# A change to a kernel

A Trainium2 kernel in raw Bass. Each change is traced through the code before it is run; then its result is given, and at the end why.

## The inputs

From the reference program:

~~~python
D_MODEL = 1024
BATCH = 1
SEQ = 256
DEPTH = 2
HEAD_DIM = 64
ROT_DIM = HEAD_DIM // 4
ROPE_THETA = 500000.0
EPS = 1e-6
Q_BLOCK = 128
A_HEADS = 4
IDX_HEADS = 8
IDX_DIM = 64
INDEX_TOPK = 256
B_HEADS = 4
MOBA_BLOCK = 256
MOBA_TOPK = 3
MOBA_Q_CHUNK = 16
C_HEADS = 4
C_VDIM = 2 * HEAD_DIM
D_FF = 2816
WIDTH_A = A_HEADS * HEAD_DIM
WIDTH_B = B_HEADS * HEAD_DIM
WIDTH_C = C_HEADS * C_VDIM
MIX_WIDTH = WIDTH_A + WIDTH_B + WIDTH_C
IN_SPLITS = (A_HEADS * HEAD_DIM, HEAD_DIM, HEAD_DIM, IDX_HEADS * IDX_DIM, IDX_DIM, IDX_HEADS,
             B_HEADS * HEAD_DIM, B_HEADS * HEAD_DIM, B_HEADS * HEAD_DIM,
             C_HEADS * 2 * HEAD_DIM, C_HEADS * 2 * HEAD_DIM, C_HEADS * C_VDIM,
             D_MODEL, D_MODEL, D_MODEL)
IN_WIDTH = sum(IN_SPLITS)
SSD_EXPAND = 2
SSD_D_INNER = SSD_EXPAND * D_MODEL
SSD_HEAD_DIM = 64
SSD_HEADS = SSD_D_INNER // SSD_HEAD_DIM
SSD_GROUPS = 4
SSD_HPG = SSD_HEADS // SSD_GROUPS
SSD_STATE = 128
SSD_CONV = 4
SSD_CHUNK = 128
def setup_inputs(seed=0):
    out = dict(first_inputs(seed))
    for name, value in second_inputs(seed + 1).items():
        if name != "x":
            out[name + "_2"] = value
    return out
def setup_inputs(seed=0):
    import zlib
    import numpy as np
    out = dict(_drawn_inputs(seed))
    spreads = {}
    factors = {'diff_subln_g': 3.215,
     'ln_ffn1_2': 5.673,
     'ln_mix_2': 3.231,
     'conv_b_2': 4.037,
     'ssd_norm_2': 19.364,
     'q_lora_norm_2': 8.0,
     'kv_lora_norm_2': 8.0,
     'q_norm_2': 8.0,
     'k_norm_2': 8.0,
     'ln_ffn2_2': 6.806,
     'd_skip_2': 8.0}
    for name, (base, spread) in spreads.items():
        noise = np.random.default_rng([zlib.crc32(name.encode()), seed]).standard_normal(out[name].shape)
        drawn = base * np.exp(spread * noise) if base else spread * noise
        out[name] = __import__('jax').numpy.asarray(drawn.astype(out[name].dtype))
    for name, factor in factors.items():
        out[name] = (out[name] * factor).astype(out[name].dtype)
    return out
~~~

## The kernel

This version passes the check below. Parts that the changes do not touch are left out, as marked.

~~~python
import concourse.bass as bass
from concourse import mybir
import numpy as np
import contextlib
F32 = mybir.dt.float32
F32R = mybir.dt.float32r
I32 = mybir.dt.int32
ALU = mybir.AluOpType
ACT = mybir.ActivationFunctionType
AX = mybir.AxisListType
T, DM, DF = 256, 1024, 2816
NP = DF // 256
NS, NR = 3, 3
# ... lines 14 to 19 left out
CUT = {0: 4, 1: 2}
# ... lines 21 to 37 stand in the diff
for _l in range(2):
    PHASES += [("ffn", _l, 2), ("mix2", _l, 0), ("ffn", _l, 3)]
# ... lines 40 to 52 left out
    def then_inc(self, sem, n):
        return self
class Lane:
# ... lines 56 to 59 left out
    def done(self, *name):
        self.n += 1
        if name:
            assert self.eng is not None or name not in self.names, name
            self.names[name] = self.n
        return self.sem, 1
    def also(self, *name):
        self.names[name] = self.n
    def last(self):
        return self.sem, self.n
    def wait_ge(self, sem, n):
        if self.held.get(id(sem), 0) < n:
            self.held[id(sem)] = n
            if self.eng is not None:
                self.eng.wait_ge(sem, n)
    def matmul(self, o, l, r, start, stop):
        return self.eng.matmul(o, l, r, start=start, stop=stop) if self.eng else Said()
    def transpose(self, o, v, ident):
        return self.eng.transpose(o, v, ident) if self.eng else Said()
    def activation(self, o, v, f, **kw):
        return self.eng.activation(o, v, f, **kw) if self.eng else Said()
    def tensor_tensor(self, o, a, b, op):
        return self.eng.tensor_tensor(o, a, b, op) if self.eng else Said()
    def tensor_scalar(self, o, a, s1, s2, op0, op1=None):
# ... lines 84 to 86 left out
    def stt(self, o, a, s, b, op0, op1):
        return self.eng.scalar_tensor_tensor(out=o, in0=a, scalar=s, in1=b, op0=op0, op1=op1) if self.eng else Said()
# ... lines 89 to 99 left out
    def max(self, o, v):
        return self.eng.max(o, v) if self.eng else Said()
    def match_replace(self, o, m, v, x):
        return self.eng.match_replace(o, m, v, x) if self.eng else Said()
    def dma_start(self, o, v):
        return self.eng.dma_start(o, v) if self.eng else Said()
class Task:
    def __init__(self, what, key, banks=(), bufs=()):
        self.what, self.key, self.banks, self.bufs = what, key, banks, bufs
class Steps:
    def __init__(self, n):
        self.before, self.after = [[] for _ in range(n)], [[] for _ in range(n)]
        self.asked = []
# ... lines 113 to 120 stand in the diff
                t.banks = tuple((n + i) % 4 for i in range(m))
                n += m
        return self
# ... lines 124 to 128 left out
FT_AT = (23, 1)
# ... lines 130 to 138 stand in the diff
    add(2, 1, "qi")
    add(3, 1, "tr", ("qi", 0), 1)
    add(3, 1, "tr", ("qi", 2), 1)
# ... lines 142 to 161 left out
    for kind, x, s, nm, tn, av in HEADS1:
        k = 1 if kind == "c" else 2
        pt = tuple((m + i) % 3 for i in range(k))
        before = [key for key, _ in had][-2:-1]
        last = [key for key, own in had if set(own) & set(pt)][-1:]
# ... lines 167 to 178 left out
    for h in range(4):
# ... lines 180 to 186 stand in the diff
    add(2, 0, "ev", "cq")
# ... lines 188 to 202 left out
    at = {}
    for s, (kind, j) in enumerate(mix2_tiles()):
# ... lines 205 to 251 left out
    for kind, j in MIX2:
# ... lines 253 to 256 left out
    last, n, out = {b: -1 for b in range(4, 8)}, 0, {}
    order = [("cq", 0), ("dkv", 0)]
    for kind, j in MIX2:
        order += [(kind, 2 * j), (kind, 2 * j + 1)] if kind == "ukv" else [(kind, j)]
    for key in order:
        if key[0] in ("xbc", "z"):
# ... lines 263 to 271 left out
def build(nc, I, consts, out, phases=PHASES):
# ... lines 273 to 276 left out
    def sb(name, shape, dt, off=None):
        size = (int(np.prod(shape[1:])) * mybir.dt.size(dt) + 31) // 32 * 32
        if off is None:
            off = where[0]
            where[0] += size
        return nc.alloc_sbuf_tensor_at(name, shape, dt, offset=1152 + off)
    PE, SC, VE, GP, SP = (Lane(sem(n)) for n in ("pe_done", "act_done", "dve_done", "pool_done", "sp_done"))
    known = {}
    def at(*name):
        return known[name] if known else (PE.sem, 1)
    ST = sb("ST", [128, NS, 2048], F32)
    WH = sb("WH", [128, NR, 2048], F32R)
    WL = sb("WL", [128, NR, 2048], F32R)
    XHL = sb("XHL", [128, 8, 2, T], F32R)
    XH, XL = XHL[:, :, 0, :], XHL[:, :, 1, :]
    X = sb("X", [128, 2, DM], F32)
    R2 = where[0]
    RH = sb("RH", [128, 16, T], F32R)
    RL = sb("RL", [128, 16, T], F32R)
    C = sb("C", [128, NCONST], F32)
    GC = sb("GC", [128, 4, 128], F32)
    RBC = sb("RBC", [128, T], F32)
    SM = sb("SM", [128, 320], F32)
# ... lines 300 to 302 left out
    ARENA = where[0]
    PS = ctx.enter_context(nc.psum_tensor("PS", [128, 8, 512], F32))
    def ar(name, shape, off, dt=F32):
        return sb(name, shape, dt, ARENA + off)
# ... lines 307 to 311 left out
    SS, SD, RR, RH2 = SM[:, 0:2], SM[:, 2:4], SM[:, 4:6], SM[:, 6:8]
    EPSC, HALFPI, SUBG, LE, GKQ = SM[:, 8:9], SM[:, 9:10], SM[:, 10:12], SM[:, 12:16], SM[:, 16:18]
    col = [18]
# ... lines 315 to 327 stand in the diff
    SQ = ar("SQ", [128, 2, 512], 32768)
    T1, T2 = ar("T1", [128, 2, 8, 16], 36864), ar("T2", [128, 2, 8, 16], 37888)
    QTA, KTA = ar("QTA", [128, 2, T], 38912), ar("KTA", [128, 1, T], 40960)
    QTB, KTB = ar("QTB", [128, 2, T], 41984), ar("KTB", [128, 2, T], 44032)
# ... lines 332 to 374 left out
    QKS, QKD, RQK, NRQ = small(32), small(32), small(32), small(16)
    SSM, RSC = small(2), small(2)
    assert col[0] <= 320
    plan, T0 = [], []
# ... lines 379 to 390 left out
        for what, i in FFN:
# ... lines 392 to 422 left out
        for kind, j in MIX2:
# ... lines 424 to 442 left out
    for kind, l, j in phases:
        T0.append(len(plan))
        if kind == "ffn":
            plan_ffn(l, j)
        elif kind == "mix1":
            plan_mix1(l)
# ... lines 449 to 457 stand in the diff
    s_st = [sem(f"st{i}_landed") for i in range(NS)]
    s_cut = {i: [sem(f"tile{i}_part{j}_landed") for j in range(n)] for i, n in CUT.items()}
    s_gain, s_x = sem("gains_landed"), [sem("x0_landed"), sem("x1_landed")]
    s_ident, s_const, s_out = sem("ident_landed"), sem("const_landed"), sem("out_stored")
# ... lines 462 to 464 left out
    landed, rounds = {}, [0] * NS
# ... lines 466 to 484 left out
    for gi, g in enumerate(groups):
# ... lines 486 to 490 left out
    NCONSTS = 16 * (1 + sum(len(g) for g in groups[1:]) + 8)
    def gcol(name, i=0):
        gi, r = rows[name]
        return GC[:, gi, r + i:r + i + 1]
    def gain(p, k):
        kind, l, j = phases[p]
# ... lines 497 to 504 left out
    OUT0 = {"mix1": 29, "mix2": 50}
# ... lines 506 to 508 left out
    TURNS = {"qi": (0, 0, 4, QTI), "ki": (1, 384, 1, KTI), "qa": (1, 0, 2, QTA), "ka": (1, 256, 1, KTA),
             "qb": (0, 0, 2, QTB), "kb": (0, 256, 2, KTB), "qc": (1, 0, 4, QTC), "kc": (0, 0, 4, KTC)}
    HEADS = {"misc": (1, 5, ((0, 4, 0), (4, 1, 1))), "qkb": (0, 8, ((0, 4, 2), (4, 4, 3))), "qc": (1, 8, ((0, 8, 4),)),
             "kc": (0, 8, ((0, 8, 5),))}
    GO = {"ffn": 33, "mix1": 33, "mix2": 54}
    def of(t):
        return slice(t * 128, (t + 1) * 128)
    def half(n):
        return slice(n * 512, (n + 1) * 512)
# ... lines 518 to 522 left out
    def x_left(p, own, h):
# ... lines 524 to 530 stand in the diff
            if b in freed:
                PE.wait_ge(*at(*freed[b]))
    def turn_x(e, p, own, h):
        src = X if not own else MG if phases[p][0] == "mix1" else M1
        for k in range(4 * h, 4 * h + 4):
            b = XBANKS[own][k]
            clear(b)
            for t in range(2):
                if own:
                    e.wait_ge(*at("m", p, t, k // 4))
                else:
                    x_ready(e, p, t, k // 4)
                m = e.transpose(PS[:, b, of(t)], src[:, t, k * 128:(k + 1) * 128], ident)
            m.then_inc(*e.done("xt", p, own, k))
            freed[b] = ("xl", p, own, k)
    def turn_gains(e, gi, b):
        clear(b)
        n = nrows[gi]
        e.transpose(PS[:, b, 0:n], ROWS[0:n, gi, :], ident[0:n, 0:n]).then_inc(*e.done("gt", gi))
        freed[b] = ("gc", gi)
    def r_row(e, p, b):
        clear(b)
        e.wait_ge(*at("rr", p))
        for t in range(2):
# ... lines 555 to 560 stand in the diff
            wh, wl = view(WH, tile), view(WL, tile)
# ... lines 562 to 589 stand in the diff
                if s == 0 and k == 3:
                    turn_x(e, p, "", 1)
                if tile in CUT:
                    e.wait_ge(*at("lo", tile, k * CUT[tile] // 8))
# ... lines 594 to 603 left out
    def wide(e, tile, hi, lo, ks, banks, first, last, cols, off=0):
        wh, wl = view(WH, tile), view(WL, tile)
# ... lines 606 to 612 left out
    def first_tile(e, p, banks, cols):
        for k in range(4):
# ... lines 615 to 617 left out
            wh, wl = view(WH, T0[p]), view(WL, T0[p])
# ... lines 619 to 624 left out
    def square_out(e, p, s):
        j = s - OUT0[phases[p][0]]
        h, n = j // 2, j % 2
        tile, banks = T0[p] + s, OBANKS[j % 2]
        wh, wl = view(WH, tile), view(WL, tile)
# ... lines 630 to 649 left out
    def tensor_qk(e, b, hh, qT, kT):
        r = slice(64 * hh, 64 * hh + 64)
        e.matmul(PS[:, b, 0:128], qT[r, 0:128], kT[r, 0:128], True, True)
        return e.matmul(PS[:, b, 128:384], qT[r, 128:256], kT[r, 0:256], True, True)
    def tensor_task1(e, p, w):
# ... lines 655 to 664 stand in the diff
            for c in range(c0, min(c0 + 2, n)):
# ... lines 666 to 668 left out
            m.then_inc(*e.done("tr", p, name, c0))
# ... lines 670 to 725 left out
            e.wait_ge(*at("lo", tile))
# ... lines 727 to 783 left out
        what, key, banks = w.what, w.key, w.banks
# ... lines 785 to 923 left out
            e.wait_ge(*at("lo", tile))
# ... lines 925 to 996 left out
    def tensor_program(e):
# ... lines 998 to 1002 left out
        for p, (kind, l, j) in enumerate(phases):
            if kind == "ffn":
                tensor_ffn(e, p)
            elif kind == "mix1":
# ... lines 1007 to 1009 left out
# ... lines 1010 to 1020 stand in the diff
        e.activation(WH[:, i, j * m:(j + 1) * m], ST[:, i, j * m:(j + 1) * m], ACT.Copy).then_inc(*e.done("hi", i, j))
    def gains_at(p):
        kind, l, j = phases[p]
        return rows["norm_g" if kind == "mix1" or kind == "ffn" and j < 2 else
                    "ln_mix" if kind == "mix2" else ("ln_ffn1", "ln_ffn2")[j - 2]][0]
    def split_x_hi(e, p, own, h):
# ... lines 1027 to 1030 left out
        for k in range(4 * h, 4 * h + 4):
            e.wait_ge(*at("xt", p, own, k))
            e.activation(XH[:, k, :], PS[:, XBANKS[own][k], 0:256], ACT.Copy,
                         scale=0.5 if own else gain(p, k)).then_inc(*e.done("xh", p, own, k))
    def rms(e, p):
        for t in range(2):
# ... lines 1037 to 1039 left out
            e.activation(JK[:, :], X[:, t, :], ACT.Square, accum_out=SS[:, t:t + 1]).then_inc(*e.done())
        e.wait_ge(*e.last())
        e.activation(SD, SS, ACT.Sqrt, bias=EPSC, scale=1.0 / DM).then_inc(*e.done("sd", p))
    def scalar_tables(e):
        e.wait_ge(*at("le"))
        e.activation(LE, LE, ACT.Exp).then_inc(*e.done("lexp"))
        for blk, (RC, RS, nf) in enumerate(((RC1, RS1, 8), (RC2, RS2, 32))):
# ... lines 1047 to 1078 stand in the diff
                    split_x_hi(e, p + 1, "", 0)
            else:
                weights_hi(e, t0 + s + 2)
# ... lines 1082 to 1093 stand in the diff
        if j == 0:
            split_x_hi(e, p, "o", 1)
        if j == 3 and p + 1 < len(phases):
            split_x_hi(e, p + 1, "", 0)
    def scalar_task1(e, p, w):
        what, key, banks = w.what, w.key, w.banks
# ... lines 1100 to 1114 left out
        elif what == "gate":
# ... lines 1116 to 1118 left out
            for t in range(2):
                e.activation(G3[:, key // 2, t, half(key % 2)], PS[:, b + t, :], ACT.Tanh,
                             scale=RH2[:, t:t + 1]).then_inc(*e.done("ev", p, key, t))
# ... lines 1122 to 1203 left out
        what, key, banks = w.what, w.key, w.banks
# ... lines 1205 to 1323 left out
        elif what in ("gate2", "gate1"):
# ... lines 1325 to 1384 left out
    def scalar_program(e):
# ... lines 1386 to 1391 left out
        for p, (kind, l, j) in enumerate(phases):
            if kind == "ffn":
                scalar_ffn(e, p)
            elif kind == "mix1":
                scalar_mix1(e, p)
            else:
                scalar_mix2(e, p)
# ... lines 1399 to 1407 stand in the diff
        c = slice(j * m, (j + 1) * m)
        e.wait_ge(*at("hi", i, j))
# ... lines 1410 to 1418 stand in the diff
            e.stt(XL[:, k, :], PS[:, XBANKS[own][k], 0:256], 0.5 if own else gain(p, k), XH[:, k, :].bitcast(F32),
                  ALU.mult, ALU.subtract).then_inc(*e.done("xl", p, own, k))
    def rms_end(e, p):
# ... lines 1422 to 1425 left out
        e.tensor_scalar(RH2, RR, 0.5, None, ALU.mult).then_inc(*e.done("rh2", p))
# ... lines 1427 to 1429 left out
        e.tensor_copy(RBC[:, :], PS[:, b, 0:256]).then_inc(*e.done("rbc", p))
    def gains_end(e, gi, b):
        e.wait_ge(*at("gt", gi))
        e.tensor_copy(GC[:, gi, 0:nrows[gi]], PS[:, b, 0:nrows[gi]]).then_inc(*e.done("gc", gi))
# ... lines 1434 to 1455 left out
    def vector_tables_end(e):
        e.wait_ge(*at("lexp"))
        for l in range(2):
            e.tensor_tensor(LNEG[:, l:l + 1], LE[:, 2 * l + 1:2 * l + 2], LE[:, 2 * l:2 * l + 1],
                            ALU.subtract).then_inc(*e.done())
        e.wait_ge(*e.last())
        for l in range(2):
            e.tensor_scalar(LNEG[:, l:l + 1], LNEG[:, l:l + 1], float(LAM0[l]), None, ALU.subtract).then_inc(*e.done("lam", l))
        for blk, (RC, RS, nf) in enumerate(((RC1, RS1, 8), (RC2, RS2, 32))):
            e.wait_ge(*at("cos", blk))
            e.tensor_scalar(RS[:, :, 0:nf], RS[:, :, nf:2 * nf], -1.0, None, ALU.mult).then_inc(*e.done())
# ... lines 1467 to 1526 stand in the diff
        h4 = U[u][:, :, 0:nh * 64].rearrange("p t (h d) -> p t h d", d=64)
        e.wait_ge(*at("hr", p, key))
        e.tensor_tensor(h4, h4, HR[:, 0:2 * nh].rearrange("p (t h) -> p t h", t=2).unsqueeze(3).to_broadcast([128, 2, nh, 64]),
                        ALU.mult).then_inc(*e.done("hmul", p, key))
        e.wait_ge(s_const, NCONSTS)
# ... lines 1532 to 1536 left out
    def rope1(e, p, u, h0, n):
# ... lines 1538 to 1540 left out
        e.wait_ge(*at("rope_tables", 0))
# ... lines 1542 to 1546 left out
        e.tensor_tensor(h4, a, b, ALU.add).then_inc(*e.done())
# ... lines 1548 to 1556 stand in the diff
                e.tensor_scalar(GC[:, 1 + i, 0:120], GC[:, 1 + i, 0:120], 0.5, None, ALU.mult).then_inc(*e.done())
                e.tensor_scalar(SUBG[:, i:i + 1], gcol("subln", i), float(1.0 - LAM0[i]), None, ALU.mult).then_inc(*e.done())
            e.also("gains")
        elif what == "ev":
            j, name = key
            b, cols = (4, 6)[j % 2] + 1, M1COLS[name]
            e.wait_ge(*at("tile", T0[p] + (1, 3, 5, 6, 8, 10, 12)[j]))
# ... lines 1564 to 1660 left out
        elif what == "ft":
            c = 4 + key
            e.wait_ge(*at("oh", p, c))
            e.stt(RL[:, c, :], PS[:, banks[0], 0:256], SUBG[:, l:l + 1], RH[:, c, :].bitcast(F32), ALU.mult,
                  ALU.subtract).then_inc(*e.done("ol", p, c))
# ... lines 1666 to 1676 stand in the diff
            residual(e, p, 0, 1, 2)
# ... lines 1678 to 1684 stand in the diff
                vector_tail(e, p, s)
                continue
            for w in MIX1S.before[s]:
                vector_task1(e, p, w)
            if s == 0:
# ... lines 1690 to 1696 stand in the diff
# ... lines 1697 to 1752 left out
        what, key, banks = w.what, w.key, w.banks
# ... lines 1754 to 1961 left out
    def vector_mix2(e, p):
        for s in range(54):
# ... lines 1964 to 1973 left out
            if s == 0:
# ... lines 1975 to 1981 stand in the diff
                vector_task2(e, p, w)
            if s in (45, 49):
                n = (s - 45) // 4
                for t in range(2):
                    v = G1[:, t, half(n)]
                    e.wait_ge(*at("tile", T0[p] + s))
                    e.wait_ge(*at("gate1", p, n, t))
                    e.stt(v, v, 1.0, PS[:, 4 + 2 * n + t, :], ALU.add, ALU.mult).then_inc(*e.done("g", p, t, n))
# ... lines 1990 to 1992 left out
    def vector_program(e):
# ... lines 1994 to 2000 left out
        for p, (kind, l, j) in enumerate(phases):
            if kind == "ffn":
                vector_ffn(e, p)
            elif kind == "mix1":
# ... lines 2005 to 2013 stand in the diff
            e.wait_ge(*at("ev", p, "qi", 1))
            rope1(e, p, 0, 0, 8)
            e.also("rope", p, "qi")
# ... lines 2017 to 2023 left out
        elif what == "hm":
            u, nh, _ = HEADS[key]
# ... lines 2026 to 2037 left out
    def pool_mix1(e, p):
        for s in range(33):
# ... lines 2040 to 2046 stand in the diff
            if s == 26:
                for n in range(2):
                    for t in range(2):
                        e.wait_ge(*at("g", p, 1, t, n))
                        e.tensor_tensor(MG[:, t, half(n)], MG[:, t, half(n)], G3[:, 1, t, half(n)],
                                        ALU.add).then_inc(*e.done("m1", p, t, n))
    def pool_task2(e, p, w):
        what, key = w.what, w.key
# ... lines 2055 to 2103 left out
        elif what == "gated":
# ... lines 2105 to 2111 left out
                e.tensor_tensor(SQS[:, :, :], SQS[:, :, :], SQT[:, :, :], ALU.add).then_inc(*e.done("sqs", p, key))
# ... lines 2113 to 2133 stand in the diff
                pool_mix2(e, p)
    def load_tile(e, i):
        k, cols, pieces = plan[i]
# ... lines 2137 to 2142 stand in the diff
    def load_part(e, i, j):
        k, cols, pieces = plan[i]
# ... lines 2145 to 2158 left out
        for gi in range(1, 4):
# ... lines 2160 to 2163 left out
        l, what = j // 4, j % 4
# ... lines 2165 to 2194 left out
    def sync_program(e):
# ... lines 2196 to 2205 left out
        for i in range(NS, NT):
            load_tile(e, i)
            for j in range(2 * (i - NS), 2 * (i - NS) + 2):
                if j < NCONSTS // 16:
# ... lines 2210 to 2225 stand in the diff
        lane.begin(None)
        program(lane)
    for lane, _ in programs:
        known.update({name: (lane.sem, n) for name, n in lane.names.items()})
    with ctx:
        with nc.Block() as block:
            @block.sync
            def _(e):
# ... lines 2234 to 2236 left out
            def _(e):
# ... lines 2238 to 2240 left out
            def _(e):
# ... lines 2242 to 2244 left out
            def _(e):
# ... lines 2246 to 2248 left out
            def _(e):
# ... lines 2250 to 2274 left out
~~~

## The check

Each version is built for the chip and then run in the instruction-level simulator with its race detector on. The run must end, and the outputs must be finite and agree with the reference within bounds. A version can fail by a data race, a semaphore race, a deadlock, NaN or inf, wrong values, a read of memory that it has not written, or a refusal by the build. The simulator fills memory that was never written with NaN and refuses most reads of bytes that still belong to an earlier tile.

## Change 1, to the kernel above

~~~diff
--- before.py
+++ after.py
@@ -21,17 +21,18 @@
 PIECES = {"ident": (0, 128), "cmask": (128, 384), "tri": (512, 128), "sel": (640, 32), "inv1": (672, 8),
           "inv2": (680, 32), "ones": (712, 128)}
 NCONST = 840
-FFN = [("g", 0), ("u", 0), ("g", 1), ("u", 1)]
-for _i in range(2, NP):
-    FFN += [("g", _i), ("u", _i), ("d", _i - 2)]
-FFN += [("d", NP - 2), ("d", NP - 1)]
+FFN = [(_w, _i) for _i in range(NP) for _w in ("g", "u")] + [("d", _i) for _i in range(NP)]
 UP_AT = {i: FFN.index(("u", i)) for i in range(NP)}
 GATE_AT = {i: FFN.index(("g", i)) for i in range(NP)}
+DOWN = 2 * NP
+HIDDEN_AT = [max(UP_AT[i] + 1, 3) for i in range(NP - 1)] + [UP_AT[NP - 1] + 2]
+PRODUCTS = (("m1", 0, "q", 1, 0), ("m2", 2, "q", 3, 1), ("m3", 6, "q", 2, 3), ("m6", 5, "t", 2, 6), ("m5", 3, "t", 0, 4),
+            ("m7", 4, "t", 1, 5), ("m4", 1, "t", 3, 2))
+MBANK = {_n: _b for _n, _, _, _, _b in PRODUCTS}
 MIX2 = [("xbc", 0), ("uq", 0), ("gate2", 0), ("uq", 1), ("uq", 2), ("ukv", 0), ("uq", 3), ("ukv", 1), ("xbc", 1),
         ("xbc", 2), ("gate2", 1), ("xbc", 3), ("xbc", 4), ("xbc", 5), ("xbc", 6), ("xbc", 7), ("xbc", 8), ("xbc", 9),
         ("xbc", 10), ("xbc", 11), ("mla", 0), ("mla", 1), ("z", 0), ("z", 1), ("z", 2), ("gate1", 0), ("z", 3),
         ("gate1", 1), ("z", 4), ("z", 5), ("z", 6), ("z", 7)]
-FFN_POOL, MIX1_POOL, MIX2_POOL = (), (), ()
 PHASES = []
 for _l in range(2):
     PHASES += [("ffn", _l, 0), ("mix1", _l, 0), ("ffn", _l, 1)]
@@ -113,8 +114,7 @@
     def add(self, step, where, what, key=None, nbanks=0, bufs=()):
         t = Task(what, key, nbanks, bufs)
         (self.before if where == 0 else self.after)[step].append(t)
-    def close(self):
-        n = 0
+    def close(self, n=0):
         for s in range(len(self.before)):
             for t in self.before[s] + self.after[s]:
                 m = t.banks
@@ -130,9 +130,6 @@
 def mix1_steps():
     S = Steps(33)
     add = S.add
-    add(0, 0, "setup", 1, 1)
-    add(0, 1, "setup", 2, 1)
-    add(1, 0, "setup", 3, 1)
     add(1, 1, "gains")
     for j, (s, name) in enumerate(((2, "qi"), (4, "misc"), (6, "qkb"), (7, "vb"), (9, "qc"), (11, "kc"), (13, "vc"))):
         add(s, 0, "ev", (j, name))
@@ -180,7 +177,7 @@
         add(*FT_AT, "ft", h, 1)
     for j in range(6):
         add(15 + 2 * j, 0, "gate", j)
-    return S.close()
+    return S.close(3)
 def mix2_steps():
     S = Steps(54)
     add = S.add
@@ -315,13 +312,19 @@
     def small(n):
         col[0] += n
         return SM[:, col[0] - n:col[0]]
-    ROWS, LP, LQ = ar("ROWS", [128, 4, 128], 0), ar("LP", [128, 2, 4, 64], 20480), ar("LQ", [128, 4, 64], 24576)
-    POS, POF = ar("POS", [128, 4], 28672, I32), ar("POF", [128, 4], 28704)
-    ANG = [ar("ANG0", [128, 3, 2, 8], 28736), ar("ANG1", [128, 3, 2, 32], 28992)]
-    GS, US = ar("GS", [128, 2, 2, T], 2048), ar("US", [128, 2, 2, T], 2048 + 4096)
-    GB, UB = ar("GB", [128, 2, T], 32768), ar("UB", [128, 2, T], 32768 + 2048)
-    HB = RH[:, :, :].rearrange("p (a b) t -> p a b t", b=2)
-    HL = RL[:, :, :].rearrange("p (a b) t -> p a b t", b=2)
+    ROWS, LP, LQ = ar("ROWS", [128, 4, 128], 0), ar("LP", [128, 2, 4, 64], 8192), ar("LQ", [128, 4, 64], 10240)
+    POS, POF = ar("POS", [128, 4], 11264, I32), ar("POF", [128, 4], 11296)
+    ANG = [ar("ANG0", [128, 3, 2, 8], 11328), ar("ANG1", [128, 3, 2, 32], 11520)]
+    GS, EB = ar("GS", [128, 2, T], 79872), ar("EB", [128, 2, T], 81920)
+    HPLACE = [R2 + 3584 * (8 - i) if i < 9 else ARENA + 32768 + 3584 * (10 - i) for i in range(NP)]
+    H8 = [sb(f"H8_{i}", [128, 1024], F32, a)[:, :] for i, a in enumerate(HPLACE)]
+    HL = [sb(f"HL{i}", [128, 1024], F32R, a)[:, 128:] for i, a in enumerate(HPLACE)]
+    HH = [ar(f"HH{i}", [128, 896], 40448 + 3584 * i, F32R)[:, :] for i in range(NP)]
+    TS = [ar(f"TS{i}", [128, 2048], 8192 * i)[:, :] for i in range(3)]
+    TL = [ar(f"TL{i}", [128, 2048], 8192 * i, F32R)[:, :] for i in range(3)]
+    TH = [ar("TH0", [128, 2048], 24576, F32R)[:, :]]
+    TH += [XHL[:, 4 * i:4 * i + 4].rearrange("p k a t -> p (k a t)") for i in range(2)]
+    UM = TS[2][:, 0:512]
     G3 = ar("G3", [128, 3, 2, DM], 0)
     U = [ar("U0", [128, 2, 512], 24576)[:, :, :], ar("U1", [128, 2, 512], 28672)[:, :, :]]
     MG = ar("MG", [128, 2, DM], 24576)
@@ -449,9 +452,7 @@
         else:
             plan_mix2(l)
     NT = len(plan)
-    POOLED = set()
-    for p, (kind, l, j) in enumerate(phases):
-        POOLED |= {T0[p] + s for s in {"ffn": FFN_POOL, "mix1": MIX1_POOL, "mix2": MIX2_POOL}[kind]}
+    SUMMED = {T0[p] + DOWN + i: (p, i) for p, (kind, _, _) in enumerate(phases) if kind == "ffn" for i in range(NP)}
     def view(W, i):
         k, cols, _ = plan[i]
         return W[:, i % NR, 0:k * cols].rearrange("p (k c) -> p k c", c=cols)
@@ -524,7 +525,7 @@
         if own:
             return T0[p] + {"mix1": 24, "mix2": 41}[phases[p][0]]
         kind = phases[p - 1][0]
-        return T0[p - 1] + (UP_AT[NP - 1] if kind == "ffn" else OUT0[kind] + 1 + 2 * h)
+        return T0[p - 1] + (DOWN + NP - 1 if kind == "ffn" else OUT0[kind] + 1 + 2 * h)
     freed = {}
     def clear(*banks):
         for b in banks:
@@ -555,6 +556,21 @@
             m = e.matmul(PS[:, b, of(t)], RR[:, t:t + 1].to_broadcast([128, 128]), ident, True, True)
         m.then_inc(*e.done("rrow", p))
         freed[b] = ("rbc", p)
+    def tensor_product(e, p, i, name, a, kind, c, b):
+        tile = T0[p] + DOWN + i
+        c = slice(c * 512, (c + 1) * 512)
+        if kind == "q":
+            wh, wl = WH[:, tile % NR, c], WL[:, tile % NR, c]
+        else:
+            wh, wl = TH[i % 3][:, c], TL[i % 3][:, c]
+            e.wait_ge(*at("tl", p, i))
+        e.wait_ge(*at("hl", p, i))
+        if i == 0:
+            clear(b)
+        fh, fl = HH[i][:, of(a)], HL[i][:, of(a)]
+        e.matmul(PS[:, b, :], fh, wh, i == 0, False)
+        e.matmul(PS[:, b, :], fh, wl, False, False)
+        return e.matmul(PS[:, b, :], fl, wh, False, i == NP - 1)
     def tensor_ffn(e, p):
         for s, (what, i) in enumerate(FFN):
             tile = T0[p] + s
@@ -562,28 +578,28 @@
             if tile not in CUT:
                 e.wait_ge(*at("lo", tile))
             if what == "d":
-                last = i == NP - 1
-                e.wait_ge(*at("hl", p, i))
-                for n in range(2):
-                    for t in range(2):
-                        b = 2 * n + t
-                        if i == 0:
-                            clear(b)
-                        for k in range(2):
-                            fh, fl = HB[:, i % 4, k, of(t)], HL[:, i % 4, k, of(t)]
-                            e.matmul(PS[:, b, :], fh, wh[:, k, half(n)], i == 0 and k == 0, False)
-                            e.matmul(PS[:, b, :], fh, wl[:, k, half(n)], False, False)
-                            m = e.matmul(PS[:, b, :], fl, wh[:, k, half(n)], False, last and k == 1)
-                        if last:
-                            m.then_inc(*e.done("o", p, t, n))
-                            freed[b] = ("x", p, t, n)
-                        elif n * t:
-                            m.then_inc(*e.done("tile", tile))
-                        if last and n == 1 and t == 0 and p + 1 < len(phases):
-                            turn_x(e, p + 1, "", 0)
-                if last:
-                    e.also("tile", tile)
+                if i < NP - 2:
+                    for name, a, kind, c, b in PRODUCTS:
+                        m = tensor_product(e, p, i, name, a, kind, c, b)
+                    m.then_inc(*e.done("tile", tile))
+                elif i == NP - 2:
+                    e.wait_ge(*at("lo", tile + 1))
+                    for name, a, kind, c, b in PRODUCTS:
+                        for j in (i, i + 1):
+                            m = tensor_product(e, p, j, name, a, kind, c, b)
+                        m.then_inc(*e.done(name, p))
+                        if name == "m3":
+                            e.also("tile", tile)
+                            e.also("tile", tile + 1)
+                    freed.update({0: ("um", p), 1: ("x", p, 1, 1), 2: ("x", p, 0, 1), 3: ("x3", p), 4: ("x", p, 1, 0),
+                                  5: ("x7", p), 6: ("um", p)})
+                    if p + 1 < len(phases):
+                        turn_x(e, p + 1, "", 0)
                 continue
+            if p == 0 and s == 18:
+                e.wait_ge(s_const, NCONSTS)
+                for gi in range(1, 4):
+                    turn_gains(e, gi, gi - 1)
             b = 4 + 2 * (what == "u")
             clear(b, b + 1)
             for k in range(8):
@@ -655,10 +671,7 @@
         what, key, banks = w.what, w.key, w.banks
         first = p == 1
         clear(*banks)
-        if what == "setup" and first:
-            e.wait_ge(s_const, NCONSTS)
-            turn_gains(e, key, banks[0])
-        elif what == "tr":
+        if what == "tr":
             name, c0 = key
             u, a, n, _ = TURNS[name]
             e.wait_ge(*at("rope", p, name))
@@ -1010,11 +1023,11 @@
     def weights_hi(e, i):
         if i >= NT:
             return
-        n = plan[i][0] * plan[i][1]
+        a, n = 512 if i in SUMMED else 0, plan[i][0] * plan[i][1]
         if i >= NR:
             e.wait_ge(*at("tile", i - NR))
         e.wait_ge(*landed[i])
-        e.activation(WH[:, i % NR, 0:n], ST[:, i % NS, 0:n], ACT.Copy).then_inc(*e.done("hi", i))
+        e.activation(WH[:, i % NR, a:n], ST[:, i % NS, a:n], ACT.Copy).then_inc(*e.done("hi", i))
     def weights_hi_part(e, i, j):
         m = plan[i][0] * plan[i][1] // CUT[i]
         e.wait_ge(s_cut[i][j], 16)
@@ -1047,32 +1060,43 @@
             e.wait_ge(*at("angle", blk))
             e.activation(RS[:, :, nf:2 * nf], ANG[blk][:, 0], ACT.Sin).then_inc(*e.done("sin", blk))
             e.activation(RC[:, :, 0:nf], ANG[blk][:, 2], ACT.Sin, scale=-1.0, bias=HALFPI).then_inc(*e.done("cos", blk))
+    def sums_hi(e, p, i):
+        e.wait_ge(*at("ts", p, i))
+        if i in (1, 2):
+            e.wait_ge(*at("tile", T0[p] + UP_AT[NP - 1]))
+        elif i > 2:
+            e.wait_ge(*at("tile", T0[p] + DOWN + i - 3))
+        e.activation(TH[i % 3], TS[i % 3], ACT.Copy).then_inc(*e.done("th", p, i))
+    def hidden_hi(e, p, i):
+        e.wait_ge(*at("s4", p, i))
+        e.activation(HH[i], H8[i][:, 128:], ACT.Copy).then_inc(*e.done("hh", p, i))
     def scalar_ffn(e, p):
         t0 = T0[p]
         for s in range(len(FFN)):
             for i in range(NP):
-                if s == max(UP_AT[i] + 2, 4):
-                    e.wait_ge(*at("m", p, i))
-                    if i >= 4:
-                        e.wait_ge(*at("tile", t0 + FFN.index(("d", i - 4))))
-                    e.activation(HB[:, i % 4], US[:, i % 2], ACT.Copy).then_inc(*e.done("hh", p, i))
-            for i in range(NP):
                 if s == UP_AT[i] + 1:
                     e.wait_ge(*at("tile", t0 + UP_AT[i]))
-                    if i:
-                        e.wait_ge(*at("us", p, i - 1))
-                    e.activation(UB[:, :, :], PS[:, 6:8, 256:512], ACT.Copy).then_inc(*e.done("ub", p, i))
+                    e.wait_ge(*at("gs", p, i))
+                    e.activation(EB[:, :, :], PS[:, 6:8, 256:512], ACT.Copy).then_inc(*e.done("ub", p, i))
                 if s == GATE_AT[i] + 1:
                     e.wait_ge(*at("tile", t0 + GATE_AT[i]))
                     if i:
-                        e.wait_ge(*at("gs", p, i - 1))
-                    e.activation(GB[:, :, :], PS[:, 4:6, 256:512], ACT.Copy).then_inc(*e.done("gb", p, i))
+                        e.wait_ge(*at("us", p, i - 1))
+                    e.activation(EB[:, :, :], PS[:, 4:6, 256:512], ACT.Copy).then_inc(*e.done("gb", p, i))
             if s == 0 and p == 0:
                 split_x_hi(e, p, "", 1)
                 for j in range(CUT[1]):
                     weights_hi_part(e, 1, j)
                 weights_hi(e, 2)
                 rms(e, p)
+            elif s == DOWN:
+                sums_hi(e, p, 1)
+                weights_hi(e, t0 + s + 2)
+            elif s == len(FFN) - 2:
+                weights_hi(e, t0 + s + 2)
+                e.wait_ge(*at("m1", p))
+                e.wait_ge(*at("tile", t0 + DOWN + NP - 3))
+                e.activation(UM, PS[:, MBANK["m1"], :], ACT.Copy, scale=0.5).then_inc(*e.done("uv", p))
             elif s == len(FFN) - 1:
                 weights_hi(e, t0 + s + 2)
                 if p + 1 < len(phases):
@@ -1082,12 +1106,18 @@
                 if s == 0:
                     split_x_hi(e, p, "", 1)
                     rms(e, p)
-            if p == 0 and s == 24:
+            if s == DOWN - 2:
+                sums_hi(e, p, 0)
+            if p == 0 and s == 17:
                 scalar_tables(e)
             for i in range(NP):
                 if s == max(UP_AT[i] + 1, 3):
                     e.wait_ge(*at("gg", p, i))
-                    e.activation(GS[:, i % 2], GS[:, i % 2], ACT.Silu).then_inc(*e.done("silu", p, i))
+                    e.activation(GS[:, :, :], GS[:, :, :], ACT.Silu).then_inc(*e.done("silu", p, i))
+                if s == HIDDEN_AT[i] + 2:
+                    hidden_hi(e, p, i)
+            if DOWN <= s < len(FFN) - 2:
+                sums_hi(e, p, s + 2 - DOWN)
     def scalar_tail(e, p, s):
         j = s - OUT0[phases[p][0]]
         weights_hi(e, T0[p] + s + 2)
@@ -1399,9 +1429,9 @@
     def weights_lo(e, i):
         if i >= NT:
             return
-        n = plan[i][0] * plan[i][1]
+        a, n = 512 if i in SUMMED else 0, plan[i][0] * plan[i][1]
         e.wait_ge(*at("hi", i))
-        e.tensor_tensor(WL[:, i % NR, 0:n], ST[:, i % NS, 0:n], WH[:, i % NR, 0:n].bitcast(F32),
+        e.tensor_tensor(WL[:, i % NR, a:n], ST[:, i % NS, a:n], WH[:, i % NR, a:n].bitcast(F32),
                         ALU.subtract).then_inc(*e.done("lo", i))
     def weights_lo_part(e, i, j):
         m = plan[i][0] * plan[i][1] // CUT[i]
@@ -1410,9 +1440,6 @@
         e.tensor_tensor(WL[:, i, c], ST[:, i, c], WH[:, i, c].bitcast(F32), ALU.subtract).then_inc(*e.done("lo", i, j))
         if j == CUT[i] - 1:
             e.also("lo", i)
-    def vector_lo(e, i):
-        if i not in POOLED:
-            weights_lo(e, i)
     def split_x_lo(e, p, own, h):
         for k in range(4 * h, 4 * h + 4):
             e.wait_ge(*at("xh", p, own, k))
@@ -1467,60 +1494,91 @@
             e.tensor_copy(RC[:, :, nf:2 * nf], RC[:, :, 0:nf]).then_inc(*e.done("rope_tables", blk))
     def residual(e, p, t, n, b):
         e.wait_ge(*at("o", p, t, n))
-        if phases[p][0] == "ffn":
-            e.stt(X[:, t, half(n)], PS[:, b, :], RH2[:, t:t + 1], X[:, t, half(n)], ALU.mult,
-                  ALU.add).then_inc(*e.done("x", p, t, n))
-        else:
-            e.tensor_tensor(X[:, t, half(n)], PS[:, b, :], X[:, t, half(n)], ALU.add).then_inc(*e.done("x", p, t, n))
+        e.tensor_tensor(X[:, t, half(n)], PS[:, b, :], X[:, t, half(n)], ALU.add).then_inc(*e.done("x", p, t, n))
+    def sums_lo(e, p, i):
+        e.wait_ge(*at("th", p, i))
+        e.tensor_tensor(TL[i % 3], TS[i % 3], TH[i % 3].bitcast(F32), ALU.subtract).then_inc(*e.done("tl", p, i))
+    def hidden_lo(e, p, i):
+        e.wait_ge(*at("hh", p, i))
+        e.tensor_tensor(HL[i], H8[i][:, 128:], HH[i].bitcast(F32), ALU.subtract).then_inc(*e.done("hl", p, i))
+    def add_product(e, p, name, t, n, f, *done):
+        e.wait_ge(*at(name, p))
+        x = X[:, t, half(n)]
+        e.stt(x, PS[:, MBANK[name], :], f, x, ALU.mult, ALU.add).then_inc(*e.done(*done))
+    def add_um(e, p, t, n):
+        x = X[:, t, half(n)]
+        e.tensor_tensor(x, x, UM, ALU.add).then_inc(*e.done("xu", p, t, n))
     def vector_ffn(e, p):
         t0 = T0[p]
         for s in range(len(FFN)):
-            if s == len(FFN) - 1:
-                residual(e, p, 0, 0, 0)
-                residual(e, p, 1, 0, 1)
-                residual(e, p, 0, 1, 2)
-                if p + 1 < len(phases):
-                    split_x_lo(e, p + 1, "", 0)
-                residual(e, p, 1, 1, 3)
-                vector_lo(e, t0 + s + 2)
-                continue
             for i in range(NP):
-                if s == max(UP_AT[i] + 2, 4):
-                    e.wait_ge(*at("hh", p, i))
-                    e.tensor_tensor(HL[:, i % 4], US[:, i % 2], HB[:, i % 4].bitcast(F32),
-                                    ALU.subtract).then_inc(*e.done("hl", p, i))
-            for i in range(NP):
-                if s == max(UP_AT[i] + 1, 3):
-                    e.wait_ge(*e.last())
-                    e.tensor_tensor(GS[:, i % 2], GS[:, i % 2], RBC[:, :].unsqueeze(1).to_broadcast([128, 2, T]),
-                                    ALU.mult).then_inc(*e.done("gg", p, i))
                 if s == UP_AT[i] + 1:
                     e.wait_ge(*at("ub", p, i))
-                    e.wait_ge(*e.last())
-                    e.tensor_tensor(US[:, i % 2], PS[:, 6:8, 0:256], UB[:, :, :], ALU.add).then_inc(*e.done("us", p, i))
+                    e.tensor_tensor(H8[i][:, 0:512], PS[:, 6:8, 0:256], EB[:, :, :], ALU.add).then_inc(*e.done("us", p, i))
+                if s == max(UP_AT[i] + 1, 3):
+                    e.wait_ge(*at("rbc", p))
+                    e.wait_ge(*at("gs", p, i))
+                    e.tensor_tensor(GS[:, :, :], GS[:, :, :], RBC[:, :].unsqueeze(1).to_broadcast([128, 2, T]),
+                                    ALU.mult).then_inc(*e.done("gg", p, i))
                 if s == GATE_AT[i] + 1:
                     e.wait_ge(*at("gb", p, i))
                     e.wait_ge(*e.last())
-                    e.tensor_tensor(GS[:, i % 2], PS[:, 4:6, 0:256], GB[:, :, :], ALU.add).then_inc(*e.done("gs", p, i))
+                    e.tensor_tensor(GS[:, :, :], PS[:, 4:6, 0:256], EB[:, :, :], ALU.add).then_inc(*e.done("gs", p, i))
             if s == 0:
                 split_x_lo(e, p, "", 1)
             if s == 0 and p == 0:
                 for j in range(CUT[1]):
                     weights_lo_part(e, 1, j)
-            vector_lo(e, t0 + s + 2)
+            if s == len(FFN) - 2:
+                add_product(e, p, "m1", 1, 1, 0.5, "x1", p)
+            if s == DOWN:
+                sums_lo(e, p, 1)
+            if s < len(FFN) - 1:
+                weights_lo(e, t0 + s + 2)
+            if s == DOWN - 2:
+                sums_lo(e, p, 0)
             if s == 1:
                 rms_end(e, p)
             if s == 2:
                 row_end(e, p, 3)
             for i in range(NP):
-                if s == max(UP_AT[i] + 1, 3):
+                if s == HIDDEN_AT[i]:
                     e.wait_ge(*at("silu", p, i))
-                    e.wait_ge(*e.last())
-                    e.tensor_tensor(US[:, i % 2], GS[:, i % 2], US[:, i % 2], ALU.mult).then_inc(*e.done("m", p, i))
-            if p == 0 and s == 22:
+                    e.wait_ge(*at("un", p, i))
+                    e.tensor_tensor(H8[i][:, 0:512], GS[:, :, :], H8[i][:, 0:512], ALU.mult).then_inc(*e.done("m", p, i))
+                if s == HIDDEN_AT[i] + 2:
+                    hidden_lo(e, p, i)
+            if DOWN <= s < len(FFN) - 2:
+                sums_lo(e, p, s + 2 - DOWN)
+            if p == 0 and s == 16:
                 vector_tables(e)
-            if p == 0 and s == 26:
+            if p == 0 and s == 18:
+                for gi in range(1, 4):
+                    gains_end(e, gi, gi - 1)
                 vector_tables_end(e)
+            if s == len(FFN) - 1:
+                e.wait_ge(*at("x1", p))
+                add_product(e, p, "m2", 1, 1, 0.5, "x", p, 1, 1)
+                add_product(e, p, "m3", 1, 0, 0.5, "x3", p)
+                e.wait_ge(*at("uv", p))
+                e.wait_ge(*at("m6", p))
+                e.stt(UM, PS[:, MBANK["m6"], :], 0.5, UM, ALU.mult, ALU.add).then_inc(*e.done("um", p))
+                e.wait_ge(*e.last())
+                add_um(e, p, 1, 0)
+                add_um(e, p, 0, 0)
+                e.wait_ge(*at("xu", p, 1, 0))
+                add_product(e, p, "m5", 1, 0, -0.5, "x", p, 1, 0)
+                e.wait_ge(*at("xu", p, 0, 0))
+                add_product(e, p, "m5", 0, 0, -0.5, "x5", p)
+                e.wait_ge(*e.last())
+                add_product(e, p, "m7", 0, 0, 0.5, "x", p, 0, 0)
+                e.wait_ge(*at("xu", p, 0, 1))
+                add_product(e, p, "m7", 0, 1, 0.5, "x7", p)
+                if p + 1 < len(phases):
+                    split_x_lo(e, p + 1, "", 0)
+                e.wait_ge(*at("x7", p))
+                add_product(e, p, "m4", 0, 1, -0.5, "x", p, 0, 1)
+                weights_lo(e, t0 + s + 2)
     def head_muls(e, p, key):
         u, nh, gains = HEADS[key]
         l = phases[p][1]
@@ -1548,9 +1606,7 @@
     def vector_task1(e, p, w):
         what, key, banks = w.what, w.key, w.banks
         l = phases[p][1]
-        if what == "setup" and p == 1:
-            gains_end(e, key, banks[0])
-        elif what == "gains" and p == 1:
+        if what == "gains" and p == 1:
             e.wait_ge(*e.last())
             for i in range(2):
                 e.tensor_tensor(GKQ[:, i:i + 1], GC[:, 1 + i, 126:127], GC[:, 1 + i, 127:128], ALU.mult).then_inc(*e.done())
@@ -1666,11 +1722,11 @@
     def vector_tail(e, p, s):
         j = s - OUT0[phases[p][0]]
         if j < 2:
-            vector_lo(e, T0[p] + s + 2)
+            weights_lo(e, T0[p] + s + 2)
             if j == 0:
                 split_x_lo(e, p, "o", 1)
         elif j == 2:
-            vector_lo(e, T0[p] + s + 2)
+            weights_lo(e, T0[p] + s + 2)
             residual(e, p, 0, 0, 4)
             residual(e, p, 1, 0, 5)
         else:
@@ -1678,7 +1734,7 @@
             if p + 1 < len(phases):
                 split_x_lo(e, p + 1, "", 0)
             residual(e, p, 1, 1, 3)
-            vector_lo(e, T0[p] + s + 2)
+            weights_lo(e, T0[p] + s + 2)
     def vector_mix1(e, p):
         for s in range(33):
             if s >= 29:
@@ -1690,7 +1746,7 @@
                 split_x_lo(e, p, "", 1)
             if s == 28:
                 split_x_lo(e, p, "o", 0)
-            vector_lo(e, T0[p] + s + 2)
+            weights_lo(e, T0[p] + s + 2)
             if s == 1:
                 rms_end(e, p)
             for w in MIX1S.after[s]:
@@ -1975,7 +2031,7 @@
                 split_x_lo(e, p, "", 1)
             if s == 47:
                 split_x_lo(e, p, "o", 0)
-            vector_lo(e, T0[p] + s + 2)
+            weights_lo(e, T0[p] + s + 2)
             if s == 1:
                 rms_end(e, p)
             for w in MIX2S.after[s]:
@@ -2005,9 +2061,6 @@
                 vector_mix1(e, p)
             else:
                 vector_mix2(e, p)
-    def pool_lo(e, i):
-        if i in POOLED:
-            weights_lo(e, i)
     def pool_task1(e, p, w):
         what, key = w.what, w.key
         if what == "qi":
@@ -2040,7 +2093,6 @@
             for w in MIX1S.before[s]:
                 if w.what != "hm":
                     pool_task1(e, p, w)
-            pool_lo(e, T0[p] + s + 2)
             for w in MIX1S.before[s] + MIX1S.after[s]:
                 if w.what == "hm" or w in MIX1S.after[s]:
                     pool_task1(e, p, w)
@@ -2113,21 +2165,67 @@
             else:
                 e.also("sqs", p, key)
     def pool_mix2(e, p):
-        e.wait_ge(*at("x", p - 1, 1, 1))
+        e.wait_ge(*at("x", p - 1, 0, 1))
         for q in range(2):
             e.memset(CB[:, q, :, 0:3], 0.0).then_inc(*e.done())
         e.also("pad", p)
         for s in range(54):
             for w in MIX2S.before[s]:
                 pool_task2(e, p, w)
-            pool_lo(e, T0[p] + s + 2)
             for w in MIX2S.after[s]:
                 pool_task2(e, p, w)
+    def pool_ffn(e, p):
+        t0 = T0[p]
+        for s in range(len(FFN)):
+            for i in range(NP - 1):
+                if s == HIDDEN_AT[i]:
+                    scale_up(e, p, i)
+                if s == HIDDEN_AT[i] + 1:
+                    pair_sums(e, p, i)
+            if DOWN - 2 <= s < len(FFN) - 2:
+                tile_sums(e, p, s + 2 - DOWN)
+            if s == DOWN:
+                scale_up(e, p, NP - 1)
+            if s == HIDDEN_AT[NP - 1]:
+                pair_sums(e, p, NP - 1)
+        e.wait_ge(*at("um", p))
+        add_um(e, p, 0, 1)
+    def scale_up(e, p, i):
+        h = H8[i][:, 0:512].rearrange("p (k t) -> p k t", k=2)
+        e.wait_ge(*at("us", p, i))
+        e.wait_ge(*at("rbc", p))
+        e.tensor_tensor(h, h, RBC[:, :].unsqueeze(1).to_broadcast([128, 2, T]), ALU.mult).then_inc(*e.done("un", p, i))
+    def pair_sums(e, p, i):
+        a21, a11, a22, a12, s1, s3, s2, s4 = (H8[i][:, of(j)] for j in range(8))
+        e.wait_ge(*at("m", p, i))
+        e.tensor_tensor(s1, a21, a22, ALU.add).then_inc(*e.done("s1", p, i))
+        e.tensor_tensor(s3, a11, a21, ALU.subtract).then_inc(*e.done())
+        e.wait_ge(*at("s1", p, i))
+        e.tensor_tensor(s2, s1, a11, ALU.subtract).then_inc(*e.done("s2", p, i))
+        e.wait_ge(*at("s2", p, i))
+        e.tensor_tensor(s4, a12, s2, ALU.subtract).then_inc(*e.done("s4", p, i))
+    def tile_sums(e, p, i):
+        tile = T0[p] + DOWN + i
+        q = [ST[:, tile % NS, j * 512:(j + 1) * 512] for j in range(4)]
+        t1, t2, t4 = TS[i % 3][:, 0:512], TS[i % 3][:, 1024:1536], TS[i % 3][:, 1536:2048]
+        e.wait_ge(*landed[tile])
+        if i > 2:
+            e.wait_ge(*at("tile", tile - 3))
+        elif p == 0 and i < 2:
+            e.wait_ge(*at("gt", 3))
+            e.wait_ge(*at("cos", 1))
+            e.wait_ge(*at("rope_tables", 1))
+        e.tensor_tensor(TS[i % 3][:, 0:1024].rearrange("p (a c) -> p a c", a=2),
+                        ST[:, tile % NS, 512:1536].rearrange("p (a c) -> p a c", a=2),
+                        q[0].unsqueeze(1).to_broadcast([128, 2, 512]), ALU.subtract).then_inc(*e.done("t1", p, i))
+        e.wait_ge(*at("t1", p, i))
+        e.tensor_tensor(t2, q[2], t1, ALU.add).then_inc(*e.done("t2", p, i))
+        e.wait_ge(*at("t2", p, i))
+        e.tensor_tensor(t4, t2, q[3], ALU.subtract).then_inc(*e.done("ts", p, i))
     def pool_program(e):
         for p, (kind, l, j) in enumerate(phases):
             if kind == "ffn":
-                for s in range(len(FFN)):
-                    pool_lo(e, T0[p] + s + 2)
+                pool_ffn(e, p)
             elif kind == "mix1":
                 pool_mix1(e, p)
             else:
@@ -2137,6 +2235,8 @@
         o = ST[:, i % NS, 0:k * cols].rearrange("p (k c) -> p k c", c=cols)
         if i >= NS:
             e.wait_ge(*at("lo", i - NS))
+            if i - NS in SUMMED:
+                e.wait_ge(*at("ts", *SUMMED[i - NS]))
         for w, c0 in pieces:
             n = w.shape[1]
             e.dma_start(o[:, :, c0:c0 + n], w.rearrange("(k p) c -> p k c", p=128)).then_inc(s_st[i % NS], 16)
@@ -2210,16 +2310,15 @@
                     load_const(e, j)
             for p, (kind, l, _) in enumerate(phases):
                 if kind == "mix2" and i == T0[p] + 4:
-                    e.wait_ge(*at("x", p - 1, 1, 1))
+                    e.wait_ge(*at("x", p - 1, 0, 1))
                     load_params(e, l)
                 for n in range(8):
                     if kind == "mix2" and i == T0[p] + (30, 30, 35, 35, 36, 37, 40, 42)[n]:
                         load_decay(e, p, l, n)
         p = len(phases) - 1
-        for n in range(2):
-            for t in range(2):
-                e.wait_ge(*at("x", p, t, n))
-                e.dma_start(out[0, of(t), half(n)], X[:, t, half(n)]).then_inc(s_out, 16)
+        for t, n in ((1, 1), (1, 0), (0, 0), (0, 1)):
+            e.wait_ge(*at("x", p, t, n))
+            e.dma_start(out[0, of(t), half(n)], X[:, t, half(n)]).then_inc(s_out, 16)
         e.wait_ge(s_out, 64)
     programs = ((SP, sync_program), (SC, scalar_program), (VE, vector_program), (GP, pool_program), (PE, tensor_program))
     for lane, program in programs:
~~~

### Trace

1. The hunks, in order.
- `FFN` becomes 22 gate/up steps then 11 down steps; `DOWN`, `HIDDEN_AT`, `PRODUCTS`, `MBANK` are new (banks 0 to 6).
- `close(n=0)`, mix1 called with 3; the three "setup" tasks go.
- Arena map: `LP`, `LQ`, `POS`, `ANG` move; `GS` shrinks from `[128, 2, 2, T]` to `[128, 2, T]`; `EB` replaces `GB` and `UB`; `H8`, `HH`, `TS`, `TL`, `TH`, `UM` are new, and `HL` is no longer a view of `RL`.
- `POOLED` is replaced by `SUMMED`; `x_left` after an ffn phase gives tile `DOWN + NP - 1`.
- PE: `tensor_product`, seven products per down tile; gains are turned at step 18.
- Scalar: `a = 512` on summed tiles, `sums_hi`, `hidden_hi`, `EB` copies, single-buffer SiLU, `uv`.
- Vector: the matching `lo` work, a new residual chain, single-buffer gate work.
- Mix tails: `vector_lo` becomes `weights_lo`; the Pool lo work goes.
- Pool: `pool_ffn`, `scale_up`, `pair_sums`, `tile_sums`, `add_um`.
- Sync: loads also wait for `ts`; output order changes; two waits move to `x, p-1, 0, 1`.

2. Step indices. The comprehension gives g0, u0, g1, u1, and so on. Hence `GATE_AT[i]` = 2i, `UP_AT[i]` = 2i+1, `DOWN` = 22. `HIDDEN_AT` is 3 for i=0, 4 for i=1, 6 for i=2, up to 20 for i=9, and 23 for i=10.

3. Is the seven-product algebra right? The slots of `H8` are k0t0, k0t1, k1t0, k1t1, so row 1 is t1 and row 2 is t0. `HH` index 0 is a11, 1 a22, 2 a12, 3 s1, 4 s3, 5 s2, 6 s4. With B11=q1, B12=q0, B21=q3, B22=q2: the first sum writes q1-q0 = -T1 and q2-q0 = T3, then T2 = q2-T1 and T4 = T2-q3. The m5 bank therefore holds -M5, and both of its additions use -0.5. M4 is subtracted once, in (0,1). X(1,1) gets m1+m2, X(1,0) gets UM+m3+M5, X(0,0) gets UM+M5+m7, X(0,1) gets UM+m7-M4. The algebra closes. Row scaling moves from `RH2` to `scale_up` with `RBC`, and the half is the 0.5 factor. Quarter q0 is never a direct operand, so `a = 512` is sound.

4. Do the overlapping `H8` places collide? `H8_i` is 4096 bytes at a pitch of 3584, so s4 of i lies on columns 0:128 of `H8_(i-1)`, its a21. That slot is last read by s1 and s3 of i-1, and `e.wait_ge(*at("s2", p, i))` follows both on the Pool counter before s4 of i. `HL` starts at column 128, so it is not overwritten. `H8_0` ends at R2+32768, exactly the end of `RL`. `H8_9` is at 36352 and ends at 40448, where `HH0` begins; `HH10` ends at 79872, where `GS` begins; `EB` ends at 83968. These close.

5. Space. The printed buffers before the arena sum to 73728+16384+8192+32768+3360+2048+1024+1280 = 138784 bytes; lines 300 to 302 are left out. With 83968 and the base of 1152 the known total is 223904, against 229376 active bytes. The Trainium skill's page on SBUF takes 16 KiB from that for software-descriptor scratch; whether this build reserves it is not printed. The total cannot be formed, so some risk of refusal stays.

6. Is `EB` safe with one buffer for both uses? On Scalar, `gb` i waits for `us` i-1, the last reader of the up copy, and `ub` i waits for `gs` i, the reader of the gate copy. Trips: `gb` 0 at step 1, `ub` 0 at 2, `gb` 1 at 3 after `us` 0. The last pair is `gb` 10 at 21 and `ub` 10 at 22. Both directions are held.

7. Is `GS` safe with one buffer? For i=5, `gs` is at 11, `gg` at 12, SiLU at 12, `m` at `HIDDEN_AT[5]`=12, and `gs` 6 at 13. Vector waits for `silu` 5 before `m` 5, and `gs` 6 follows that with `e.wait_ge(*e.last())`. The middle trips close. For i=10, `gg` is at 22 and `m` at 23, and no `gs` 11 exists.

8. The first trip differs, because `max(UP_AT[0] + 1, 3)` is 3, not 2, and `GATE_AT[1] + 1` is also 3. Vector's loop at step 3 runs:
- i=0: `gg` 0, which multiplies `GS` by `RBC`.
- i=1: `s == GATE_AT[i] + 1`, waits for `gb` 1 and `e.last()`, then writes `GS` as `PS[:, 4:6, 0:256]` plus `EB`. This is `gs` 1.
- Only later in the step, in the loop on `HIDDEN_AT`, does Vector wait for `silu` 0 and form `m` 0 from `GS`.

9. Does a wait order SiLU 0 against `gs` 1? Scalar at step 3 first issues the `EB` copy `gb` 1, waiting for the gate tile and `us` 0. Then come `weights_hi(e, t0 + s + 2)` and, at the end, `e.wait_ge(*at("gg", p, i))` and `e.activation(GS[:, :, :], GS[:, :, :], ACT.Silu)`. `gs` 1 waits for `gb` 1, which lies before the SiLU in Scalar's program, so it does not cover the SiLU. `e.last()` is `gg` 0, on Vector's own lane. SiLU 0 waits for `gg` 0, which lies before `gs` 1. Once `gg` 0 and `gb` 1 are done, both engines may write the same 2048 bytes per partition. The overview page of the Trainium skill says engines run in parallel and are ordered only by semaphores. Nothing orders the pair.

10. Does some other wait close it? Before the change `GS[:, i % 2]` gave gate 0 and gate 1 different halves; that separation went with the resize. `un` 0 on Pool concerns `H8`, not `GS`. The PE's `clear` of banks 4 and 5 concerns PSUM. The race stands, and in every ffn phase. Independently, `m` 0 always follows `gs` 1 in Vector's program, so even with a lucky order hidden block 0 is formed from gate 1's data, and `gg` 1 at step 4 rescales whatever is left.

11. Can a deadlock come earlier? Up to step 3, `gs` 0 follows `gb` 0, `us` 0 follows `ub` 0, and `rbc` is written at Vector step 2 before `gg` 0. `scale_up` 0 needs `us` 0 and `rbc` only. Later, `tile_sums` 0 on Pool at step 20 needs `gt` 3 (PE step 18), `cos` 1 (Scalar step 17) and `rope_tables` 1 (Vector step 18), all ahead of `sums_hi` 0 at Scalar step 20. No cycle is seen.

12. Remaining places, briefly. `UM` lies in `TS[2]`, which is last used by i=8, and the `uv` write waits for tile `DOWN + NP - 3` = `DOWN`+8. `TH[1]` and `TH[2]` lie in `XHL`, and their first writes wait for the last up tile. ST reuse waits for both `lo` and `ts`. Pool's new operands are all SBUF. The final `x` in Vector's order is (0,1), matching the moved waits; waits in left-out lines cannot be checked.

13. Weighing. First met is the unordered access of `GS` by SiLU 0 on Scalar and `gs` 1 on Vector at step 3 of the first ffn phase, a missing order on every schedule. The wrong hidden block 0 would only show at the output comparison. The space total is an unproven risk. The forecast is a data race on `GS`.

Verdict before the run: it fails with a data race (chance of passing: 3 in 100).

### Result

The version failed with a data race.

~~~text
RaceCondition: Single-core race (core 0)
READ(GS_73) without proper synchronization with prior op WRITE(GS_73) which is DVE instruction #27, but this READ is only synchronized with DVE instructions through #26.
Prior Instruction I-5014 : DVE TensorTensor wait:S[dve_done]>=26 out=[dt.float32@GS_73_set:[[512, 128], [1, 512]]] in=[dt.float32@PS_set+2048:[[4096, 128], [512, 2], [1, 256]], dt.float32@EB_74_set:[[512, 128], [1, 512]]] op=AluOpType.add  update:S[dve_done]++1
Current Instruction I-1357 : ACT Activation wait:S[dve_done]>=26 out=[dt.float32@GS_73_set:[[512, 128], [1, 512]]] in=[dt.float32@GS_73_set:[[512, 128], [1, 512]], 0, 1, 0] func=ActivationFunctionType.Silu  update:S[act_done]++1
~~~

## Trying a fix

Step 9 found this: DVE #27, reading `PS` from element 2048, is `gs` 1; the ACT Silu is `silu` 0, and both wait only for DVE 26, `gg` 0. `gs` 1 must follow `m` 0, which waits for `silu` 0; moving it needs no second buffer.

~~~diff
--- before.py
+++ after.py
@@ -1521,8 +1521,4 @@
                     e.tensor_tensor(GS[:, :, :], GS[:, :, :], RBC[:, :].unsqueeze(1).to_broadcast([128, 2, T]),
                                     ALU.mult).then_inc(*e.done("gg", p, i))
-                if s == GATE_AT[i] + 1:
-                    e.wait_ge(*at("gb", p, i))
-                    e.wait_ge(*e.last())
-                    e.tensor_tensor(GS[:, :, :], PS[:, 4:6, 0:256], EB[:, :, :], ALU.add).then_inc(*e.done("gs", p, i))
             if s == 0:
                 split_x_lo(e, p, "", 1)
@@ -1549,4 +1545,8 @@
                 if s == HIDDEN_AT[i] + 2:
                     hidden_lo(e, p, i)
+                if s == GATE_AT[i] + 1:
+                    e.wait_ge(*at("gb", p, i))
+                    e.wait_ge(*e.last())
+                    e.tensor_tensor(GS[:, :, :], PS[:, 4:6, 0:256], EB[:, :, :], ALU.add).then_inc(*e.done("gs", p, i))
             if DOWN <= s < len(FFN) - 2:
                 sums_lo(e, p, s + 2 - DOWN)
~~~

At step 3 the loop now reaches `m` 0 at i=0 before `gs` 1 at i=1; `e.last()` then covers `m` 0 and, through its wait, `silu` 0. For later blocks `m` already lies a step earlier. No buffer grows. No new cycle shows: `m` 0 needs `un` 0, and the `weights_lo` now ahead needs only an earlier tile. The residual tail and left-out lines have not run under this change, so a hidden fault remains possible. Chance of passing: 77 in 100.

The patched version failed with a data race.

~~~text
PsumBankConflict: PSUM bank conflict (core 0): Activation READ(PS) and the earlier DVE READ(PS) both use PSUM bank 0, partitions 0-31, and nothing orders them: the earlier instruction is DVE instruction #150 and engine Activation is only synchronized with DVE instructions through #148. Two engines may not access one 2048-byte PSUM bank within the same 32-partition quadrant at the same time, reads included and whether or not their bytes overlap (here partitions 0-127 on DVE and 0-127 on Activation): the bank is one single-ported RAM per partition and the hardware does not arbitrate. On trn2 the NEFF runs to completion and NRT reports TRAINIUM_NC_ERROR_TYPE_PSUM_COLLISION (NRT_EXEC_COMPLETED_WITH_ERR, code 1004), a colliding read can return corrupted data and a colliding Activation or DVE write is mostly dropped; measured for every pairing of a PE write, an Activation read or write and a DVE read or write in one block, clean across quadrants and across banks. Order the two with a semaphore wait, or put them on different banks. (neuron-cc's scheduler fences such pairs, in a pass concour
~~~

### A second try, on top of the first

The first fault is gone; one that it hid now shows. The message, cut at its end, sets an Activation read of PSUM bank 0 beside DVE #150, with DVE known through #148. `MBANK["m1"]` is 0, and two engines read it at step 31: Vector by `add_product(e, p, "m1", 1, 1, 0.5, "x1", p)`, Scalar by the `UM` copy `uv`. Both wait for `m1`, neither for the other. Likely #148 is the last down tile's `lo`, which PE awaits before `m1`, #149 `tl` 10, #150 `x1`. The change's pairing of `uv` with `x1` set it off. A repair can order the reads. `x1` needs nothing from `uv`, so Scalar can wait for it. Elsewhere bank 0's later release follows `um`, and `um` follows `uv`.

~~~diff
--- before.py
+++ after.py
@@ -1096,4 +1096,5 @@
                 weights_hi(e, t0 + s + 2)
                 e.wait_ge(*at("m1", p))
+                e.wait_ge(*at("x1", p))
                 e.wait_ge(*at("tile", t0 + DOWN + NP - 3))
                 e.activation(UM, PS[:, MBANK["m1"], :], ACT.Copy, scale=0.5).then_inc(*e.done("uv", p))
~~~

Scalar's read of bank 0 now follows `x1`, the only other engine's read of the `m1` product. Vector issues `x1` first in step 31, needing only `m1`, and Scalar's `weights_hi` precedes `uv`, so no cycle forms. Bank 4 is released at `x, p, 1, 0` although `x5` reads it later, but the next phase's first turn waits for `x, p, 0, 0`, which follows. Mix phases after the new map are the remaining risk. Chance of passing: 80 in 100.

The patched version passed the check.

The move of `gs` and the wait for `x1` cure the two faults, and the pass bears both out; the patched version was not run on a chip. `gs` of every block now queues behind `weights_lo`, more order than any block but 1 needs.

In the first cause, "both wait only for DVE 26" is too narrow: `gs` 1 also waits for `gb` 1. In the first try, `weights_lo` needs more than an earlier tile: it waits for `hi`, and `hi` for the tile's own load. At step 3 that load waits only for an earlier `lo`, so still no cycle forms.

Releasing bank 4 at `x5` would be firmer; the safety argued for it rests on `x_ready`, which is left out.

## Why change 1 failed

Accesses to the same bytes of SBUF from two engines, at least one of them a write, need an order through semaphores; the first message reports a write and a read without one. The old `GS[:, i % 2]` kept gates 0 and 1 apart, and the resize to `[128, 2, T]` removed that.

For PSUM the rule is by bank and quadrant, reads included, as the Trainium skill's PSUM page and the second message both state. The old `residual` left the four output banks to Vector; the new `uv` brings Scalar to one of them.

A chip can be harmed by both: only semaphores order its engines, `m` 0 reads gate 1's data whichever of `silu` 0 and `gs` 1 runs wholly first, and colliding reads can return corrupted data.

The trace in hindsight. The forecast was right. Steps 8 and 9 decided it and hold. Some details elsewhere are wrong, without effect on the verdict: step 1 puts both moved waits under Sync, though one is in `pool_mix2`, and the overlap of step 4 does not hold for i=9, because `H8_9` lies in the arena and `H8_8` at `R2`. The space doubt of step 5, which rested on left-out lines, is settled: the patched version adds no buffer, and it was built and passed.

The trace missed the second fault. Step 12 checks the bytes that `uv` writes, `UM` in `TS[2]`, but not the PSUM bank that it reads beside `x1`. The first race hid this one until `gs` was moved.

To carry over. When a double buffer becomes single in a software pipeline, run the first trips where `max(...)` delays a stage, and check that the next write is ordered after the other engine's last access and not just after an earlier instruction on its queue. For each PSUM bank, list every engine that reads or writes it: in one quadrant, two reads by different engines need an order as well.
